# A change to a kernel

A Trainium2 kernel in Tile. Each change is traced through the code before it is run; then its result is given, and at the end why.

## The inputs

From the reference program:

~~~python
D_MODEL = 1024
BATCH = 1
SEQ = 2048
DEPTH = 1
HEAD_DIM = D_MODEL // 16
ATTN_HEADS = 6
ATTN_WIDTH = ATTN_HEADS * HEAD_DIM
ATTN_PATTERNS = ((128, 1), (512, 4), (2048, 16))
HEADS_PER_PATTERN = ATTN_HEADS // len(ATTN_PATTERNS)
CONV_GROUPS = 4
CONV_WIDTH = CONV_GROUPS * HEAD_DIM
CONV_TAPS = 31
LRU_HEADS = 6
LRU_WIDTH = LRU_HEADS * HEAD_DIM
LRU_CONV_TAPS = 4
LRU_C = 8.0
MIX_WIDTH = ATTN_WIDTH + CONV_WIDTH + LRU_WIDTH
D_FF = 4 * D_MODEL
RMS_EPS = 1e-6
LN_EPS = 1e-5
Q0 = 0
K0 = Q0 + ATTN_WIDTH
V0 = K0 + ATTN_WIDTH
CA0 = V0 + ATTN_WIDTH
CG0 = CA0 + CONV_WIDTH
LG0 = CG0 + CONV_WIDTH
LX0 = LG0 + LRU_WIDTH
IN_COLS = LX0 + LRU_WIDTH
kernel_name = "hymba_style_conv_dilattn_rglru_block"
_drawn_inputs = setup_inputs
def setup_inputs(seed: int = 0) -> dict:
    key = jax.random.key(seed)
    ks = jax.random.split(key, 20)
    n = jax.random.normal
    f32 = jnp.float32
    x = n(ks[0], (BATCH, SEQ, D_MODEL), f32)
    norm1_g = 1.0 + 0.02 * n(ks[1], (DEPTH, D_MODEL), f32)
    w_in = n(ks[2], (DEPTH, D_MODEL, IN_COLS), f32) * D_MODEL ** -0.5
    conv_dw_w = n(ks[3], (DEPTH, CONV_TAPS, CONV_WIDTH), f32) * CONV_TAPS ** -0.5
    conv_dw_b = 0.02 * n(ks[4], (DEPTH, CONV_WIDTH), f32)
    conv_ln_g = 1.0 + 0.02 * n(ks[5], (DEPTH, CONV_WIDTH), f32)
    conv_ln_b = 0.02 * n(ks[6], (DEPTH, CONV_WIDTH), f32)
    lru_conv_w = n(ks[7], (DEPTH, LRU_CONV_TAPS, LRU_WIDTH), f32) * LRU_CONV_TAPS ** -0.5
    lru_conv_b = 0.02 * n(ks[8], (DEPTH, LRU_WIDTH), f32)
    blk = LRU_WIDTH // LRU_HEADS
    lru_wa = n(ks[9], (DEPTH, LRU_HEADS, blk, blk), f32) * blk ** -0.5
    lru_ba = 0.02 * n(ks[10], (DEPTH, LRU_WIDTH), f32)
    lru_wx = n(ks[11], (DEPTH, LRU_HEADS, blk, blk), f32) * blk ** -0.5
    lru_bx = 0.02 * n(ks[12], (DEPTH, LRU_WIDTH), f32)
    a_c = jax.random.uniform(ks[13], (DEPTH, LRU_WIDTH), f32, 0.9, 0.999)
    a0 = a_c ** (1.0 / LRU_C)
    lru_lambda = jnp.log(a0) - jnp.log1p(-a0)
    w_out = n(ks[14], (DEPTH, MIX_WIDTH, D_MODEL), f32) * MIX_WIDTH ** -0.5
    norm2_g = 1.0 + 0.02 * n(ks[15], (DEPTH, D_MODEL), f32)
    w_up = n(ks[16], (DEPTH, D_MODEL, D_FF), f32) * D_MODEL ** -0.5
    w_down = n(ks[17], (DEPTH, D_FF, D_MODEL), f32) * D_FF ** -0.5
    final_g = 1.0 + 0.02 * n(ks[18], (D_MODEL,), f32)
    return {"x": x, "norm1_g": norm1_g, "w_in": w_in, "conv_dw_w": conv_dw_w, "conv_dw_b": conv_dw_b,
            "conv_ln_g": conv_ln_g, "conv_ln_b": conv_ln_b, "lru_conv_w": lru_conv_w, "lru_conv_b": lru_conv_b,
            "lru_wa": lru_wa, "lru_ba": lru_ba, "lru_wx": lru_wx, "lru_bx": lru_bx, "lru_lambda": lru_lambda,
            "w_out": w_out, "norm2_g": norm2_g, "w_up": w_up, "w_down": w_down, "final_g": final_g}
def setup_inputs(seed=0):
    import zlib
    import numpy as np
    out = dict(_drawn_inputs(seed))
    spreads = {}
    factors = {'norm1_g': 5.126,
     'conv_dw_b': 31.836,
     'conv_ln_g': 59.464,
     'conv_ln_b': 64.0,
     'lru_ba': 21.866,
     'lru_bx': 43.41,
     'norm2_g': 10.456,
     'final_g': 25.334,
     'lru_conv_b': 5.156}
    for name, (base, spread) in spreads.items():
        noise = np.random.default_rng([zlib.crc32(name.encode()), seed]).standard_normal(out[name].shape)
        drawn = base * np.exp(spread * noise) if base else spread * noise
        out[name] = __import__('jax').numpy.asarray(drawn.astype(out[name].dtype))
    for name, factor in factors.items():
        out[name] = (out[name] * factor).astype(out[name].dtype)
    return out
~~~

## The kernel

This version passes the check below. Parts that the changes do not touch are left out, as marked.

~~~python
import numpy as np
import concourse.bass as bass
import concourse.tile as tile
from concourse import mybir
F32 = mybir.dt.float32
F32R = mybir.dt.float32r
AF = mybir.ActivationFunctionType
OP = mybir.AluOpType
PSUM = bass.MemoryType.PSUM
P = 128
D = 1024
S = 2048
HS = 1024
NB = 512
KT = D // P
F = 4096
HD = 64
KH = KT // 2
TCKW = {"schedule_with_timeline_sim": False}
FT = F // P
NSET = FT // 2
MEAN = 256.0 / D
RMS_EPS = 1e-6
LN_EPS = 1e-5
TAPS = 31
LTAPS = 4
PATTERNS = ((128, 1), (512, 4), (2048, 16))
MASK = -1.0e30
LOW = -10_000_000
Q_T, K_T, V_T, CA_T, CG_T, LG_T, LX_T = 0, 3, 6, 9, 11, 13, 16
MIX_ORDER = [3, 4, 5, 6, 7, 0, 1, 2]
COLUMN_ORDER = ([11, 9, 12, 10, 0, 3, -1, 1, 4, 2, 5, 16, 13, 17, 14, 18, 15],
                [11, 9, 12, 10, 0, 3, 1, 4, 2, 5, 16, 13, 17, -1, 14, 18, 15])
VW = 3 * P
A11, A12, A22, S1, S2, S3, S4, A21 = range(8)
OUT_SHARE, UP_SHARE, DOWN_SHARE = 0.7, 1.0, 1.0
T_AT = ((2, 3), (16, 17), (8, 9), (10, 11), (12, 13), (14, 15))
S_AT = ((0, 1), (4, 5), (6, 7), (18, 19), (20, 21), (22, 23))
PRODUCTS = (1, 2, 7, 6, 4, 5, 3)
MOVING = {1: A11, 2: A12, 7: S3, 6: S2, 4: A22, 5: S1, 3: S4}
VEC = {}
# ... lines 42 to 47 left out
BX_AT = _n
VEC_N = _n + 3
CONST_N = 6 * 256 + P
def shape_constants():
# ... lines 52 to 54 left out
    j = np.arange(P)[None, :]
    for g, (window, dil) in enumerate(PATTERNS):
        if g < 2:
            prev, prev_ok = i + P - j, (i + P - j) <= window // dil
# ... lines 59 to 63 left out
        for h in range(2):
            s = slopes[2 * g + h]
            for n, (dist, ok) in enumerate(((prev, prev_ok), (own, own_ok))):
                bias = -s * (dil * dist).astype(np.float32)
                at = (2 * g + h) * 256 + n * P
# ... lines 69 to 71 left out
def body(tc, xt, w_in, w_v, w_out, w_up, w_down, vecs, lru_wa, lru_wx, consts, g_row, out, out_rows):
    nc = tc.nc
    pools = {}
    def pool(name, bufs, space=None, **kw):
        if space is not None:
            kw["space"] = space
        cm = tc.tile_pool(name=name, bufs=bufs, **kw)
        pools[name] = cm
        return cm.__enter__()
    def close(*names):
        for name in names:
            pools.pop(name).__exit__(None, None, None)
# ... lines 84 to 86 left out
    pool("edge", 1, side="right").tile([P, 8], F32, name="edge")
# ... lines 88 to 90 left out
    rounded = [(xa if i < 6 else xb).tile([P, 4 * HS], F32R, name=f"rounded{i}") for i in range(7)]
# ... lines 92 to 95 left out
    def X(i):
        return rounded[i // 4][:, i % 4 * HS:(i % 4 + 1) * HS]
    def ring(tiles):
        at = [0]
        def take():
            at[0] += 1
            return tiles[(at[0] - 1) % len(tiles)]
        return take
    slot = ring([X(i) for i in range(24)])
    wide_ring = ring([X(24 + i // 2)[:, i % 2 * NB:(i % 2 + 1) * NB] for i in range(8)])
    tmp_tile = ring([fp.tile([P, NB], F32, name=f"tmp{i}") for i in range(3)])
    raw_tile = ring([fp.tile([P, NB], F32, name=f"raw{i}") for i in range(5)])
    row_tile = ring([fp.tile([P, HS], F32, name=f"row{i}") for i in range(2)])
    def z_tile():
        return zp.tile([P, HS], F32, name="z", tag="Z")
    def wide_tile():
        return wp.tile([P, HS + 32], F32, name="wide", tag="W")
    def work(h):
        return wide_tile() if h == 0 else mtile()
    def mtile():
        return mp.tile([P, 544], F32, name="m", tag="M")
    def work_pair(h):
        if h == 0:
            t = wp.tile([P, HS + 32], F32R, name="wr", tag="W")
            return t[:, :NB], t[:, NB:HS]
        return tuple(mp.tile([P, 544], F32R, name="mr", tag="M")[:, :NB] for _ in range(2))
    taken = [0]
    def main_bank():
        taken[0] += 1
        return pm.tile([P, NB], F32, name="mm", tag="mm")
    def mix_bank():
        return px.tile([P, NB], F32, name="mb", tag="mb")
    def conv_bank():
        return pc.tile([P, NB], F32, name="cb", tag="cb")
    def low():
        return tc.high_priority(offset=LOW)
    def first():
        return tc.high_priority()
# ... lines 134 to 150 left out
    ident = cst.tile([P, P], F32, name="ident")
    ones_d = cst.tile([P, P], F32, name="ones_d")
    ones_cr = cst.tile([P, P], F32R, name="ones_cr")
    vec = cst.tile([P, VEC_N], F32, name="vec")
# ... lines 155 to 160 left out
    nc.vector.tensor_copy(warm[:, :NB].rearrange("p (j n) -> p j n", j=4), fill.unsqueeze(1).to_broadcast([P, 4, P]))
    warm_bank = conv_bank()
    for _ in range(9):
        nc.tensor.matmul(warm_bank, warm[:, :P], warm[:, :NB], start=True, stop=True)
    eps_r = cst.tile([P, 1], F32, name="eps_r")
    nc.gpsimd.memset(eps_r, RMS_EPS)
    eps_l = cst.tile([P, 1], F32, name="eps_l")
    nc.gpsimd.memset(eps_l, LN_EPS)
    rcol = [cst.tile([P, HS // P], F32, name=f"rcol{h}") for h in range(2)]
    root = cst.tile([P, 16], F32, name="root")
    first_sums = root[:, 8:12]
    splus = cst.tile([P, 16], F32, name="splus")
    stat = [cst.tile([P, 96], F32, name=f"stat{h}") for h in range(2)]
    ncol = [cst.tile([P, 48], F32, name=f"ncol{h}") for h in range(2)]
    def v(name, i=0, n=1):
        at = VEC[name][0] + i
        return vec[:, at:at + n]
    def setup():
        raw = wide_tile()[:, :3 * P]
        for m, w in enumerate((lru_wa, lru_wx)):
            for j in range(2):
                at = (m + j) % 2 * HD
# ... lines 183 to 185 left out
        split(raw, gh, gl)
        for part, a in enumerate((gh, gl)):
            nc.sync.dma_start(gates_w.rearrange("t p n -> p t n")[:, :, part * P:(part + 1) * P],
                              a.bitcast(F32).rearrange("p (t n) -> p t n", t=3))
        zero = cst.tile([P, 32], F32, name="zero")
# ... lines 191 to 213 left out
        for i in nc.cur_bb.bb.instructions[mark:]:
            if i.engine in late:
                tc.add_manual_dep(i, late[i.engine].name, mybir.DependencyInfo(
                    mybir.DependencyClass.NoSync, mybir.DependencyReason.DATA), reason="late")
    def split(raw, h, l, scale=None):
        if scale is None:
            nc.scalar.copy(h, raw)
            nc.vector.tensor_sub(l, raw, h.bitcast(F32))
        else:
            nc.scalar.activation(h, raw, AF.Copy, scale=scale)
            nc.vector.scalar_tensor_tensor(l, raw, scale, h.bitcast(F32), op0=OP.mult, op1=OP.subtract)
    def load_w(src, rest=None):
# ... lines 226 to 228 left out
        if rest is None:
            nc.sync.dma_start(raw, src)
            split(raw, h, l)
            return h, l
        def part(c, cast):
            nc.sync.dma_start(raw[:, c], src[:, c])
            cast(h[:, c], raw[:, c])
            nc.vector.tensor_sub(l[:, c], raw[:, c], h[:, c].bitcast(F32))
        part(slice(0, P), nc.vector.tensor_copy)
        rest.append(lambda: part(slice(P, n), nc.scalar.copy))
        return h, l
    def products(banks, w, n, a, first_, last_):
        wh, wl = w
        ah, al = a
        sl = slice(n * P, (n + 1) * P)
        for b, bank in enumerate(banks):
            cols = slice(b * NB, (b + 1) * NB)
            nc.tensor.matmul(bank, wh[:, sl], ah[:, cols], start=first_, stop=False)
        for b, bank in enumerate(banks):
            cols = slice(b * NB, (b + 1) * NB)
            nc.tensor.matmul(bank, wh[:, sl], al[:, cols], start=False, stop=False)
        for b, bank in enumerate(banks):
            cols = slice(b * NB, (b + 1) * NB)
            nc.tensor.matmul(bank, wl[:, sl], ah[:, cols], start=False, stop=last_)
    def sum_squares(sq, k, blk, src):
        cols = slice(blk * NB, (blk + 1) * NB)
        if k == 0:
            nc.scalar.activation(sq[:, cols], src, AF.Square)
        else:
            t = tmp_tile()
            if last_square[0] is None or k < 3:
                last_square[0] = nc.scalar.activation(t, src, AF.Square)
            else:
                nc.scalar.activation(t, src, AF.Square)
            nc.vector.tensor_add(sq[:, cols], sq[:, cols], t)
    def total(bank, ones, pair):
        h, l = pair
        with first():
            nc.tensor.matmul(bank, ones, h, start=True, stop=False)
            nc.tensor.matmul(bank, ones, l, start=False, stop=True)
    def quarter_mean(bank, pair):
        nc.tensor.matmul(bank, ones_cr, pair[0], start=True, stop=False)
        nc.tensor.matmul(bank, ones_cr, pair[1], start=False, stop=True)
# ... lines 272 to 284 left out
    def project(src, group, acts, nk, evac, hook=None):
        banks = [[main_bank() if i < 2 else mix_bank() for _ in range(2)] for i in range(len(group))]
        w = {}
        rest = None if len(acts) else []
        if not len(acts):
            acts.between = lambda: w.update({i: load_w(src(t, 0), rest) for i, t in enumerate(group)})
        for k in range(nk):
            while len(acts) < k + 1:
# ... lines 293 to 295 left out
            if rest and not k:
                for b in range(2):
                    cols = slice(b * NB, (b + 1) * NB)
                    for x, y in ((0, 0), (0, 1), (1, 0)):
                        for i in range(len(group)):
                            nc.tensor.matmul(banks[i][b], w[i][x][:, :P], acts[0][y][:, cols], start=x + y == 0, stop=False)
            for i, t in enumerate(group if k or rest is None else ()):
                if k % 4 == 0 and (k or i not in w):
                    w[i] = load_w(src(t, k // 4), None if k else rest)
# ... lines 305 to 309 left out
            while len(acts) < (min(k + 2, nk) if k < 4 else nk):
                acts.more()
        for i, t in enumerate(group):
            evac(t, banks[i])
    last_x = [None]
    late = {}
    last_square = [None]
    def inproj(h, after=None):
        sq = row_tile()
        class Acts(list):
            between = None
            def more(self):
# ... lines 322 to 345 left out
        def norm():
            for blk in range(2):
                cols = slice(blk * NB, (blk + 1) * NB)
                pair = [X((8 if h else 16) + i)[:, cols] for i in range(2)]
                split(sq[:, cols], *pair)
                bank = main_bank() if h else (mix_bank, conv_bank)[blk]()
                with first():
                    quarter_mean(bank, pair)
                    nc.scalar.activation(r1[:, cols], bank, AF.Sqrt, bias=eps_r, scale=MEAN)
                    nc.vector.reciprocal(r1[:, cols], r1[:, cols])
# ... lines 356 to 358 left out
        def evac(t, banks):
            z = z_tile()
            for b, bank in enumerate(banks):
                cols = slice(b * NB, (b + 1) * NB)
                r = r1[:, cols]
# ... lines 364 to 397 left out
        def project_v():
            if h == 0:
                with tc.issue_after(last_x[0].ins):
                    nc.sync.dma_start(ident, consts[:, 6 * 256:])
            nc.sync.dma_start(rscr[tok].rearrange("(a n) -> a n", a=1), r1[0:1, :])
            rows = raw_tile()[0:8, 0:P]
            nc.sync.dma_start(rows, rscr[tok].rearrange("(c p) -> c p", p=P))
            bank = (main_bank if h else conv_bank)()
            nc.tensor.transpose(bank[:, 0:HS // P], rows, ident[0:8, 0:8])
            nc.scalar.copy(rcol[h], bank[:, :HS // P])
            for c0 in range(0, HS // P, 4):
                banks = [main_bank()[:, :VW] for _ in range(4)]
                loaded = {}
                for k, part in [(k, half) for half in ((0, 1), (2, 3)) for k in range(2)] + [(k, range(4)) for k in range(2, KT)]:
                    if k not in loaded:
                        loaded[k] = load_w(w_v[k])
                    wh, wl = loaded[k]
                    ah, al = acts[k]
                    for i in part:
                        bank = banks[i]
                        c = slice((c0 + i) * P, (c0 + i + 1) * P)
                        nc.tensor.matmul(bank, ah[:, c], wh, start=k == 0, stop=False)
                        nc.tensor.matmul(bank, ah[:, c], wl, start=False, stop=False)
                        nc.tensor.matmul(bank, al[:, c], wh, start=False, stop=k == KT - 1)
                for i, bank in enumerate(banks):
                    c = c0 + i
                    if i % 2 == 0:
# ... lines 425 to 427 left out
                    nc.sync.dma_start(vscr[h * HS + c * P:h * HS + (c + 1) * P, :], o)
        for n, grp in enumerate(cols_):
            if grp[0] < 0:
                project_v()
# ... lines 432 to 439 left out
    def loads(h):
        return nc.gpsimd if h else nc.sync
    def stores(h):
        return nc.gpsimd if h else nc.sync
    def after_all(ins, earlier):
        for i in earlier:
            tc.add_manual_dep(ins, i.name, mybir.DependencyInfo(
                mybir.DependencyClass.NoSync, mybir.DependencyReason.DATA), reason="after")
    def conv_taps(t0, n, early, tiles=(0, 1)):
        tile_, q = wide_tile if early else mtile, nc.sync if early else nc.gpsimd
# ... lines 450 to 456 left out
        for k in range(TAPS):
            for t, u, a in zip(tiles, us, ys):
                w = v("conv_dw_w", t * TAPS + k)
                if k == 0:
# ... lines 461 to 466 left out
    def conv_norm(t0, yc, early):
# ... lines 468 to 475 left out
        yield 0
        bank = conv_bank()
        mark = len(nc.cur_bb.bb.instructions)
        total(bank, ones_cr, pair)
        if early:
            after_all(nc.cur_bb.bb.instructions[mark], ready)
        yield 0
        for a in yc:
# ... lines 484 to 494 left out
        yield 0
        bank = conv_bank()
        mark = len(nc.cur_bb.bb.instructions)
        total(bank, ones_cr, pair)
        if early:
            after_all(nc.cur_bb.bb.instructions[mark], ready)
        yield 0
        nc.scalar.activation(s, bank, AF.Sqrt, bias=eps_l)
        nc.vector.reciprocal(s, s)
        yield 3.3
        for t, a in enumerate(yc):
            nc.vector.tensor_mul(a, a, s)
            nc.scalar.activation(a, a, AF.Silu, scale=v("conv_ln_g", t), bias=v("conv_ln_b", t))
        yield 1.4
        for t, a in enumerate(yc):
            q.dma_start(mscr[3 + t][:, t0:t0 + NB], a)
        yield 0
    def conv_whole(t0, n, early):
        ys = yield from conv_taps(t0, n, early)
        for c in range(0, n, NB):
            yield from conv_norm(t0 + c, [a[:, c:c + NB] for a in ys], early)
    def conv_ahead(t0):
        a, = yield from conv_taps(t0, HS, True, (0,))
        nc.sync.dma_start(cscr, a)
    def conv_rest(t0):
        for c in range(0, HS, NB):
            other = mtile()[:, :NB]
            nc.gpsimd.dma_start(other, cscr[:, c:c + NB])
            a, = yield from conv_taps(t0 + c, NB, False, (1,))
            yield from conv_norm(t0 + c, [other, a], False)
    state = cst.tile([P, 3], F32, name="state")
    rows_asked = []
    def mtile_r():
        return mp.tile([P, 544], F32R, name="mr", tag="M")[:, :NB]
    def lru_mixer(h):
        n = HS if h == 0 else NB
        early, sigmoids = {}, []
        if h == 0:
            early = dict(enumerate(work_pair(h)))
            for t in early:
                loads(h).dma_start(early[t][:, :2 * P].bitcast(F32), gates_w[t])
        for t0 in range(h * HS, (h + 1) * HS, n):
            for t in range(3):
                x = work(h)
                if t in early:
                    gw = early[t]
                else:
                    gw = mtile_r()
                asked = loads(h).dma_start(x[:, :n + 3], lscr[t][:, t0 + 29:t0 + n + 32])
                if h == 0:
                    rows_asked.append(asked.ins)
                if t not in early:
                    loads(h).dma_start(gw[:, :2 * P].bitcast(F32), gates_w[t])
                u = work(h)[:, :n]
                if h:
                    yield 0
                    yield 0
                nc.vector.tensor_scalar(u, x[:, 0:n], v("lru_conv_w", t * LTAPS), v("lru_conv_b", t), op0=OP.mult, op1=OP.add)
                for k in range(1, LTAPS):
                    if k == 2:
                        yield 1.3
                    nc.vector.scalar_tensor_tensor(u, x[:, k:k + n], v("lru_conv_w", t * LTAPS + k), u, op0=OP.mult, op1=OP.add)
                yield 1.5
                r, i = work(h)[:, :n], work(h)[:, :n]
                split_, readies = [], []
                for c in range(0, n, NB):
                    mark = len(nc.cur_bb.bb.instructions)
                    split_.append(work_pair(h))
                    split(u[:, c:c + NB], *split_[-1])
                    readies.append(nc.cur_bb.bb.instructions[mark:])
                    yield 0.7
                    yield 0
                for c, (uh, ul) in zip(range(0, n, NB), split_):
                    gate_banks = conv_bank(), mix_bank()
                    heads = slice(0, HD), slice(HD, P)
                    with first():
                        for part, (y, to) in enumerate(((uh, 0), (ul, 0), (uh, 1))):
                            for j, (bank, jp) in enumerate(zip(gate_banks, heads)):
                                gate = nc.tensor.matmul(bank, gw[jp, to * P:(to + 1) * P], y[jp], start=part == 0, stop=part == 2)
                                if h == 0 and part + j:
                                    after_all(gate.ins, [last_gate])
                                last_gate = gate.ins
                                if h == 0 and part + j == 0:
                                    after_all(gate.ins, readies[c // NB] + sigmoids[-1:])
                    for j, (bank, jp) in enumerate(zip(gate_banks, heads)):
                        other = heads[1 - j]
                        nc.scalar.activation(r[jp, c:c + NB], bank[jp], AF.Sigmoid, bias=v("lru_ba", t)[jp])
                        nc.scalar.activation(i[jp, c:c + NB], bank[other], AF.Sigmoid, bias=vec[other, BX_AT + t:BX_AT + t + 1])
                        sigmoids.append(nc.cur_bb.bb.instructions[-1])
                    yield 0
                nc.vector.tensor_mul(u, u, i)
                gg = work(h)[:, :n]
                loads(h).dma_start(gg, gscr[t][:, t0:t0 + n])
                a = work(h)[:, :n]
                nc.scalar.activation(a, r, AF.Exp, scale=splus[:, 12 + t:13 + t])
                nc.scalar.activation(r, r, AF.Tanh, scale=splus[:, 9 + t:10 + t])
                yield 0.7
                nc.scalar.activation(i, a, AF.Square)
                nc.vector.scalar_tensor_tensor(r, i, 1.0, r, op0=OP.add, op1=OP.mult)
                nc.scalar.activation(r, r, AF.Sqrt)
                yield 0.7
                nc.vector.tensor_mul(u, u, r)
                init = 0.0 if t0 == 0 else state[:, t:t + 1]
                nc.vector.tensor_tensor_scan(i, a, u, init, OP.mult, OP.add)
                if t0 + n < S:
                    nc.vector.tensor_copy(state[:, t:t + 1], i[:, n - 1:n])
                yield 2.1
                nc.vector.tensor_mul(gg, gg, i)
                yield 0.7
                stores(h).dma_start(mscr[5 + t][:, t0:t0 + n], gg)
    def attn_loads(h):
        return nc.gpsimd
    def fetch_keys(h, g, bt, half):
        load = attn_loads(h).dma_start
        c0 = h * HS + bt * NB + half * 256
        back = (P, NB, HS)[g]
        own = slice(c0, c0 + 256)
        lead = 0 if c0 < back else P if g == 0 else 256
        width = lead + 256
        raw = mtile()[:, :NB]
        for a in range(2):
            ap = slice(a * HD, (a + 1) * HD)
            load(raw[ap, :].rearrange("p (j n) -> p j n", j=2), zscr[Q_T + g][:, own].rearrange("(j p) n -> p j n", j=2))
        lows = []
        for j in range(2 if lead else 1):
            kl = mtile_r()[:, :width if lead else NB]
            lows.append(kl)
            rows = slice(j * HD, (j + 1) * HD)
            for a in range(2):
# ... lines 624 to 650 left out
    def split_keys(raw, lows, vv, lead):
        qs = mtile_r()
        nc.scalar.copy(qs, raw)
        nc.vector.tensor_sub(qs[HD:, :], raw[HD:, :], qs[HD:, :].bitcast(F32))
        keys = []
        for kl in lows:
            kh = mtile_r()[:, :kl.shape[-1]]
            nc.scalar.copy(kh, kl.bitcast(F32))
            nc.vector.tensor_sub(kl, kl.bitcast(F32), kh.bitcast(F32))
            keys += [(kh, kl)] if lead else [(kh[:, j * 256:(j + 1) * 256], kl[:, j * 256:(j + 1) * 256]) for j in range(2)]
        return qs, keys, vv, lead
    def behind(ins, main):
        tc.add_manual_dep(ins, main.name, mybir.DependencyInfo(
            mybir.DependencyClass.Sync, mybir.DependencyReason.DATA), reason="pace")
    def mixers(h):
        if h:
            yield from attention(h)
            yield from combine(h)
            yield from conv_rest(HS)
            yield from lru_mixer(h)
        else:
            yield from attention(0)
            yield from conv_whole(0, HS, True)
            yield from lru_mixer(0)
            yield from combine(0)
    aside, chores, credit = [None], [], [0.0]
    def chore():
        if chores and next(chores[0], chores) is chores:
            chores.pop(0)
    mains, seen, settled = {}, [0], {}
    held_engines = (mybir.EngineType.PE, mybir.EngineType.DVE, mybir.EngineType.Activation)
    def attention(h):
        queued = []
        def chain(i):
            if queued:
                tc.add_manual_dep(i.ins, queued[-1].name, mybir.DependencyInfo(
                    mybir.DependencyClass.NoSync, mybir.DependencyReason.DATA), reason="chain")
            queued.append(i.ins)
        sets = [(g, bt, half) for g in range(3) for bt in range(2) for half in range(2)]
        t0 = h * HS
        def bias_of(g):
            b = mtile()[:, :NB]
            attn_loads(h).dma_start(b, consts[:, g * NB:(g + 1) * NB])
            return b
        bias = bias_of(0)
        if h == 0:
            behind(nc.cur_bb.bb.instructions[-1], last_square[0].ins)
        got = fetch_keys(h, *sets[0])
        yield 0
# ... lines 700 to 724 left out
        def run_done():
            if done:
                for f in done.pop(0):
                    f()
        def values():
            nonlocal ob
            if turned[0][2] == 0:
                ob = mix_bank()
            for g, bt, u, prev, before, own, p, vv in reversed(turned):
                sl = slice(u * P, (u + 1) * P)
                for at in ((0, before), (P, own)):
# ... lines 736 to 744 left out
            if u == 3:
                batch_end(g, bt, ob)
        for n, (g, bt, half) in enumerate(sets):
            for uu in range(2):
                u = half * 2 + uu
# ... lines 750 to 757 left out
                neg = ncol[h][:, 2 * unit:2 * unit + 2]
                s = conv_bank() if h else mix_bank()
                sb = mtile()[:, :NB]
                lo = 0 if prev else P
                for j in range(2):
                    sc = s[:, j * 256:(j + 1) * 256]
                    with first():
                        for i, kk in enumerate(keys[j]):
                            if prev and g:
                                kk = kk.rearrange("p (b n) -> p b n", b=2)[:, :, uu * P:(uu + 1) * P]
# ... lines 768 to 788 left out
                def turn(g=g, bt=bt, u=u, prev=prev, before=before, own=own, sb=sb, vv=vv):
                    pt = mix_bank()
                    with first():
                        for i in range(4):
                            if i % 2 or prev:
                                chain(nc.tensor.transpose(pt[:, i * P:(i + 1) * P], sb[:, i * P:(i + 1) * P], ident))
                    if prev:
                        nc.scalar.copy(sb, pt)
                    else:
                        for j in range(2):
                            nc.scalar.copy(sb[:, j * 256 + P:j * 256 + 256], pt[:, j * 256 + P:j * 256 + 256])
                    turned.append((g, bt, u, prev, before, own, sb, vv))
# ... lines 801 to 812 left out
    def store_stats(h, g):
        st = stat[h][:, 32 * g:32 * (g + 1)]
        dst = sscr[g][h * HS:(h + 1) * HS]
        if g == 0:
            stores(h).dma_start(dst.rearrange("(u p) f -> p u f", p=P), st.rearrange("p (u f) -> p u f", f=4))
        elif g == 1:
            stores(h).dma_start(dst.rearrange("(b s r) f -> s b r f", b=2, r=4), st.rearrange("p (b r f) -> p b r f", b=2, r=4))
        else:
            for e in range(2):
                stores(h).dma_start(dst.rearrange("(s u e) f -> e s u f", u=8, e=2)[e],
                                    st[e * HD:(e + 1) * HD].rearrange("p (u f) -> p u f", f=4))
    def combine(h):
# ... lines 825 to 836 left out
        for j in range(2):
            jp = slice(j * HD, (j + 1) * HD)
            nc.vector.tensor_copy(m[jp], both[jp, :, :, j])
            nc.vector.tensor_copy(l[jp], both[jp, :, :, 2 + j])
        def wide(a):
            return a.unsqueeze(1).to_broadcast([P, 3, 16])
# ... lines 843 to 853 left out
        for g in range(3):
            for j in range(2):
                sent = stores(h).dma_start(wscr[g][j, t0:t0 + HS].rearrange("(c w) -> c w", w=16), m[j * HD:(j + 1) * HD, g, :])
                if h == 0:
                    after_all(sent.ins, rows_asked)
        yield 0
        parts = [(b, g) for b in range(2) for g in range(3)]
        held = []
        def scale():
            c, g, w, o = held.pop(0)
            nc.vector.tensor_mul(o, o, w)
            return c, g, o
        for b, g in parts:
# ... lines 867 to 871 left out
            if h:
                for i in asked:
                    behind(i.ins, mains[mybir.EngineType.DVE])
            held.append((c, g, w, o))
            yield 0
# ... lines 877 to 885 left out
    def tick(share):
# ... lines 887 to 893 left out
        at = len(traced)
        cost = next(aside[0], None)
        for i in traced[at:]:
            if i.engine in held_engines and i.engine in mains:
                tc.add_manual_dep(i, mains[i.engine].name, mybir.DependencyInfo(
                    mybir.DependencyClass.NoSync, mybir.DependencyReason.DATA), reason="step")
        seen[0] = len(traced)
        if cost is None:
# ... lines 902 to 904 left out
    def hi(i):
        return X(i)[:, :NB]
    def lo(i):
        return X(i)[:, NB:]
    def f32(a):
        return a.bitcast(F32)
    def halves(raw, h, l):
        nc.scalar.copy(h, raw)
        nc.vector.tensor_sub(l, raw, f32(h))
    OPS = {A11: (0, 1, 8, 9), S2: (2, 24, 10, 11), S3: (3, 25, 12, 13), S1: (4, 5, 14, 15), A12: (6, 26, 16, 17),
           S4: (7, 27, 18, 19), A22: (20, 21, 22, 23)}
    ACTS = (16, 8)
    CHANNELS = (0, 4, 1, 5, 2, 6, 3, 7)
    def out_at(n):
        return 1 - n // 4 % 2, n % 4 + n // 8 * 4
    def act_load(h, m, n0, n1):
        i, t0 = ACTS[m] + n0, h * HS + m * NB
        k = MIX_ORDER[n0]
        dst = rounded[i // 4].rearrange("p (s b n) -> p s b n", s=4, b=2)[:, i % 4:i % 4 + n1 - n0, 1, :]
        nc.sync.dma_start(f32(dst), mscr[k:k + n1 - n0, :, t0:t0 + NB].rearrange("k p n -> p k n"))
    def act_split(m, n):
        i = ACTS[m] + n
        halves(f32(lo(i)), hi(i), lo(i))
    def out_pair(w, pairs):
        if w in (2, 3):
            return X(20 + 2 * w), X(21 + 2 * w)
        i = w % 4 * 2
        return pairs[i:i + 2]
    plain_w = {}
    def out_load(w, tile_):
        plain_w[w] = tile_
        nc.sync.dma_start(tile_, w_out[CHANNELS[w]])
    def out_split(w, pairs):
        wh, wl = out_pair(w, pairs)
        halves(plain_w.pop(w), wh, wl)
    def out_matmuls(n, pairs, banks, ks):
        m, w = out_at(n)
        wh, wl = out_pair(w, pairs)
        bank = banks[n % 4]
        b0 = ACTS[m]
        for k in ks:
            sl = slice(k * P, (k + 1) * P)
            nc.tensor.matmul(bank, wh[:, sl], hi(b0 + k), start=k == 0, stop=False)
            nc.tensor.matmul(bank, wh[:, sl], lo(b0 + k), start=False, stop=False)
            nc.tensor.matmul(bank, wl[:, sl], hi(b0 + k), start=False, stop=k == KT - 1)
    def out_first(pairs, tiles):
        out_load(0, tiles[0])
        out_load(1, tiles[1])
        for n0, n1 in ((0, 2), (2, 4), (4, 5), (5, 8)):
            act_load(0, 1, n0, n1)
        last_act = next(i for i in reversed(nc.cur_bb.bb.instructions) if i.engine == mybir.EngineType.Activation)
        with tc.issue_after(last_act):
            out_split(0, pairs)
            for n in range(KT):
                act_split(1, n)
            out_split(1, pairs)
    def out_second(h, tiles):
        out_load(2, tiles[0])
        out_load(3, tiles[1])
        for n0, n1 in ((0, 2), (2, 4), (4, 5), (5, 8)):
            act_load(h, 0, n0, n1)
    def low_tiles(h):
        lp = pool(f"low{h}", 1, side="right", reuse_waits="tile")
        wraw = lp.tile([P, 4 * NB], F32, name="wraw")
        more = [lp.tile([P, HS], F32R, name=f"pair{5 + i}") for i in range(3)]
        plain = lp.tile([P, 3 * NB], F32, name="low")
        twos = [lp.tile([P, HS], F32, name=f"two{i}") for i in range(5)]
        ones = [lp.tile([P, NB], F32, name=f"low{i}") for i in range(3)]
        both = [t[:, i * NB:(i + 1) * NB] for t in twos for i in range(2)]
        at = [wraw[:, i * NB:(i + 1) * NB] for i in range(4)] + [plain[:, i * NB:(i + 1) * NB] for i in range(3)]
        return wraw, plain, at + ones[:1] + both[:4] + ones[1:] + both[4:], more, twos
    class Weights:
        def __init__(self, wraw, plain, at, pairs):
            self.wraw, self.plain, self.at, self.pairs = wraw, plain, at, pairs
        def load(self, f):
            at = self.at
            nc.sync.dma_start(at[2], w_up[f][:, 2 * NB:3 * NB])
            nc.sync.dma_start(at[0], w_up[f][:, 0:NB])
            nc.sync.dma_start(at[4 + f % 2 * 2], w_up[f][:, NB:2 * NB])
        def sums(self, f):
            at, b22 = self.at, self.at[4 + f % 2 * 2]
            nc.vector.tensor_sub(at[3], at[2], at[0])
            nc.vector.tensor_sub(at[2], b22, at[2])
            nc.vector.tensor_sub(at[1], b22, at[3])
        def first(self):
            halves(self.wraw[:, :HS], self.pairs[0], self.pairs[1])
        def second(self):
            halves(self.wraw[:, HS:], self.pairs[2], self.pairs[3])
        def load_plain(self, f):
            nc.sync.dma_start(self.at[5], w_up[f][:, 3 * NB:])
        def before_fourth(self):
            nc.vector.tensor_sub(self.at[7], self.at[5], self.at[1])
        def plain_(self, f):
            halves(self.plain[:, f % 2 * NB:f % 2 * NB + HS], self.pairs[4], self.pairs[5])
        def fourth(self):
            halves(self.at[7], self.pairs[6][:, :NB], self.pairs[6][:, NB:])
        def of(self, i, f):
            if i == 4:
                return self.pairs[6][:, :NB], self.pairs[6][:, NB:]
            n, c = {1: (0, 0), 6: (0, 1), 7: (2, 0), 5: (2, 1)}.get(i, (4, (i + f + 1) % 2))
            return [self.pairs[n + j][:, c * NB:(c + 1) * NB] for j in range(2)]
    def sp_order():
        queued, mark = [], [len(nc.cur_bb.bb.instructions)]
        def in_order():
            for i in nc.cur_bb.bb.instructions[mark[0]:]:
                if i.engine == mybir.EngineType.SP:
                    if queued:
                        tc.add_manual_dep(i, queued[-1].name, mybir.DependencyInfo(
                            mybir.DependencyClass.NoSync, mybir.DependencyReason.DATA), reason="queue")
                    queued.append(i)
            mark[0] = len(nc.cur_bb.bb.instructions)
        return in_order
    def outproj(h, wts, banks, begun, twos):
        at, pairs = wts.at, wts.pairs
# ... lines 1019 to 1021 left out
        names = (A21, A22, S1, A11, A12)
        tiles = [dict(zip(names, [at[i] for i in where])) for where in (
            (0, 1, 2, 3, 4), (17 if h else 5, 6, 7, 13, 15), (11, 5, 9, 7, 13), (10, 8, 3, 15, 17))]
        def where(n):
            m, w = out_at(n)
            return m, CHANNELS[w], slice(h * HS + m * NB, h * HS + (m + 1) * NB)
        def residual(n):
            m, d, tok = where(n)
            nc.sync.dma_start(e_at[n % es], xt[d][:, tok])
# ... lines 1031 to 1065 left out
        for n in range(16):
# ... lines 1067 to 1073 left out
            if 1 <= n < 4:
# ... lines 1075 to 1077 left out
                for i in nc.cur_bb.bb.instructions[mark:]:
                    if i.engine in settled:
                        tc.add_manual_dep(i, settled[i.engine].name, mybir.DependencyInfo(
                            mybir.DependencyClass.NoSync, mybir.DependencyReason.DATA), reason="settled")
            if n == 12:
                for k in (2, 3):
# ... lines 1084 to 1104 left out
    def split_op(op, k, src):
        halves(src, hi(OPS[op][k]), lo(OPS[op][k]))
    def up(h, wts, banks, rest, prologue):
        sq, tiles = rest
        at = wts.at
        a_, b, d_ = banks[0], banks[1], banks[2:4]
        tile_ = ring(at[8:14])
        OF = {1: A11, 2: A12, 3: S4, 4: A22, 5: S1, 6: S2, 7: S3}
        def product(i, f, bank, fresh):
            wh, wl = wts.of(i, f)
            for k in range(KH):
                x = OPS[OF[i]][k]
                sl = slice(k * P, (k + 1) * P)
                kw = {} if fresh else {"skip_group_check": True}
                nc.tensor.matmul(bank, wh[:, sl], hi(x), start=fresh and k == 0, stop=False, **kw)
                nc.tensor.matmul(bank, wh[:, sl], lo(x), start=False, stop=False, **kw)
                nc.tensor.matmul(bank, wl[:, sl], hi(x), start=False, stop=k == KH - 1, **kw)
        def put(q, f, t):
            nc.sync.dma_start(fscr[h, q, f], t)
        def squared(t, src):
            with first():
                nc.scalar.activation(t, src, AF.Relu)
            nc.scalar.activation(t, t, AF.Square)
# ... lines 1128 to 1143 left out
        for f in range(NSET + 1):
            last = f == NSET - 1
            def extra(stage):
                if not f:
                    start_of(stage)
                elif last:
                    prologue(stage)
            if f < NSET:
                d = d_[f % 2]
                product(1, f, a_, True)
                with first():
                    nc.scalar.copy(b, a_)
                if not last:
                    wts.load(f + 1)
                extra(0)
# ... lines 1159 to 1189 left out
            for op, o, x, y, q in sums[2:]:
                op(o, x, y)
            if f and not last:
                wts.sums(f + 1)
                wts.first()
# ... lines 1195 to 1209 left out
            if not f:
                for m in range(2):
                    bank = conv_bank()
                    quarter_mean(bank, means[m])
                    nc.scalar.activation(sq[m], bank, AF.Identity, bias=eps_r, scale=MEAN)
                    nc.scalar.dma_start(nscr[h:h + 1, m * NB:(m + 1) * NB], sq[m][0:1, :])
            elif not last:
                wts.second()
            extra(3)
# ... lines 1219 to 1223 left out
            if not f:
                wts.sums(1)
                wts.first()
            if not last:
                wts.load_plain(f + 1)
            extra(4)
# ... lines 1230 to 1236 left out
            extra(5)
            if not last:
                wts.plain_(f + 1)
                wts.before_fourth()
# ... lines 1241 to 1246 left out
        def t_tiles(t):
            return [X(i) for i in T_AT[t % 6]]
        def s_tiles(g):
            return [X(i) for i in S_AT[g % 6]]
        def two(a):
            return a.rearrange("p (k n) -> p k n", k=2)
        def s_load(g):
            n, kp = divmod(g, 8)
            nc.sync.dma_start(two(f32(s_tiles(g)[1])),
                              fscr[h, MOVING[PRODUCTS[n]], 2 * kp:2 * kp + 2].rearrange("k p n -> p k n"))
        def s_split(g):
            sh, sl = s_tiles(g)
            halves(f32(sl), sh, sl)
        def t_load(t):
            n, kp = divmod(t, 8)
            i = PRODUCTS[n]
            def block(dst, a, b):
                rows = slice(16 * a + 2 * kp, 16 * a + 2 * kp + 2)
                nc.sync.dma_start(two(dst), w_down[rows, :, b * NB:(b + 1) * NB].rearrange("k p n -> p k n"))
            if i == 1:
                block(plain_t[t] if t in plain_t else second[t % 3], 0, 0)
            if i in (2, 7, 5):
                block(kept[kp], *{2: (1, 0), 7: (1, 1), 5: (0, 1)}[i])
            if i in (7, 6, 4, 5, 3):
                block(second[t % 3], *{7: (0, 1), 6: (0, 0), 4: (1, 0), 5: (0, 0), 3: (1, 1)}[i])
        def t_sum(t):
            n, kp = divmod(t, 8)
            i = PRODUCTS[n]
            if i in (7, 5):
                nc.vector.tensor_sub(kept[kp], kept[kp], second[t % 3])
            elif i == 6:
                nc.vector.tensor_add(kept[kp], kept[kp], second[t % 3])
            elif i == 4:
                nc.vector.tensor_sub(kept[kp], second[t % 3], kept[kp])
        def t_split(t):
            n, kp = divmod(t, 8)
            th, tl = t_tiles(t)
            halves(plain_t[t] if t in plain_t else second[t % 3] if n == 0 or PRODUCTS[n] == 3 else kept[kp], th, tl)
# ... lines 1285 to 1313 left out
    def down(h, steps, banks, hooks):
        s_load, s_split, s_tiles, t_load, t_sum, t_split, t_tiles, kept, second = steps
        lp = pool(f"early{h}", 1, reuse_waits="tile")
        kept.extend(lp.tile([P, HS], F32, name=f"kept{i}") for i in range(8))
        u = lp.tile([P, 4 * NB], F32, name="u")
        sp = pool(f"second{h}", 1, side="right", reuse_waits="tile")
        second.extend(sp.tile([P, HS], F32, name=f"second{i}") for i in range(3))
        rp = pool(f"late{h}", 1, side="right", reuse_waits="tile")
        mrow = rp.tile([P, HS], F32, name="mrow")
        z1, vv, z0 = (rp.tile([P, 4 * NB], F32, name=n) for n in ("z1", "v", "z0"))
        sq = {m: rp.tile([P, NB], F32, name=f"sum{m}") for m in (1, 0)}
        if h:
            g_rows, u_sq = (mtile()[:, :NB] for _ in range(2))
        tmps = [rp.tile([P, NB], F32, name=f"square{i}") for i in range(2)]
        def part(t, j):
            return t[:, j * NB:(j + 1) * NB]
        def tok(m):
            return slice(h * HS + m * NB, h * HS + (m + 1) * NB)
        def three(t):
            return t.rearrange("p (j n) -> p j n", j=4)
        def res_load(z, m, dh):
            nc.sync.dma_start(three(z), xscr[4 * dh:4 * dh + 4, :, tok(m)].rearrange("j p n -> p j n"))
        def res_scale(z, m):
            nc.vector.tensor_mul(three(z), three(z), mrow[:, m * NB:(m + 1) * NB].unsqueeze(1).to_broadcast([P, 4, NB]))
        def squares(m, z, fresh):
            for j in range(4):
                if fresh and j == 0:
                    nc.scalar.activation(sq[m], part(z, j), AF.Square)
                else:
                    t = tmps[j % 2]
                    nc.scalar.activation(t, part(z, j), AF.Square)
                    nc.vector.tensor_add(sq[m], sq[m], t)
                if j % 2:
                    yield
        def finish(m, zs, load=None):
# ... lines 1349 to 1351 left out
            for j in range(4):
                q = tmps[(j + 1) % 2]
                nc.scalar.activation(q, part(zs[-1], j), AF.Square)
                nc.vector.tensor_add(r, r, q)
                if j % 2:
# ... lines 1357 to 1359 left out
            yield
            bank = conv_bank()
            quarter_mean(bank, pair)
            if load is not None:
# ... lines 1364 to 1370 left out
        def scaled(m, zs):
            r = sq[m]
            for dh in (1, 0):
                for j in range(4):
                    d = 4 * dh + j
                    y = part(zs[dh], j)
                    nc.vector.scalar_tensor_tensor(y, y, v("final_g", d), r, op0=OP.mult, op1=OP.mult)
                    if j % 2:
                        yield
                        for q in (j - 1, j):
                            nc.gpsimd.dma_start(out[4 * dh + q][:, tok(m)], part(zs[dh], q))
        def turn(bank, z, c):
            for j in range(4):
                nc.tensor.transpose(bank[:, j * P:(j + 1) * P], z[:, j * NB + c * P:j * NB + (c + 1) * P], ident)
        kept_rows, begun_rows = [], []
        def last_aside(kp, x):
# ... lines 1387 to 1392 left out
            if (kp, x) in ((2, 1), (2, 3), (2, 7), (3, 5)):
                bank = mix_bank()
                turn(bank, vv, len(begun_rows))
                begun_rows.append(mtile()[:, :NB])
# ... lines 1397 to 1400 left out
            if kp == 1 and x % 2:
                j = x // 2
                nc.scalar.activation(part(u, j), part(u, j), AF.Copy, scale=v("final_g", j))
            elif (kp, x) == (3, 7):
                sums = conv_bank()
                for c in range(4):
                    nc.tensor.matmul(sums[:, c:c + 1], r[:, c * P:(c + 1) * P], ones_d[:, 0:1], start=True, stop=True)
                nc.scalar.copy(first_sums, sums[:, :4])
            elif kp in (4, 5, 6) and x == 4 or (kp, x) == (6, 7):
                c = len(kept_rows)
                kept_rows.append(mix_bank() if c < 3 else conv_bank())
                turn(kept_rows[c], u, c)
        def rows_done(c):
# ... lines 1414 to 1428 left out
        def ahead(g):
            mark = len(nc.cur_bb.bb.instructions)
            ahead_(g)
            if copied_out and g % 8 < 2:
                for i in nc.cur_bb.bb.instructions[mark:]:
                    if i.engine == mybir.EngineType.Activation and "DMA" not in type(i).__name__.upper():
                        after_all(i, copied_out[1:2])
            elif g % 8 == 2:
                copied_out.clear()
        def ahead_(g):
            for name, to, do in (("s load", 6, s_load), ("s split", 3, s_split), ("sum", 4, t_sum), ("split", 3, t_split), ("load", 6, t_load)):
                while upto[name] < min(g + to, 56):
                    do(upto[name])
                    upto[name] += 1
# ... lines 1443 to 1458 left out
        def evac(i, j):
            if i == 1:
                nc.scalar.copy(part(u, j), banks[j])
            elif i == 7:
                copied_out.append(nc.scalar.copy(part(vv, j), banks[j]).ins)
            elif i == 6:
                nc.vector.tensor_add(part(u, j), part(u, j), banks[j])
            else:
                z = {2: z0, 4: z1, 5: z0, 3: vv}[i]
                nc.vector.tensor_add(part(z, j), part(z, j), banks[j])
                if h and i == 5:
                    nc.vector.tensor_add(part(vv, j), part(vv, j), banks[j])
# ... lines 1471 to 1536 left out
        def again():
            nc.gpsimd.dma_start(three(z1), yscr[:, :, tok(0)].rearrange("j p n -> p j n"))
        return finish(0, (z1, vv), again)
    def run(gen):
        for _ in gen:
            pass
# ... lines 1543 to 1545 left out
    with tc.high_priority(offset=-1500):
        run(mixers(0))
    def left_pairs(h):
        bp = pool(f"pairs{h}", 1, reuse_waits="tile")
        return [bp.tile([P, HS], F32R, name=f"pair{i}") for i in range(5)]
    pairs = []
    def between(n):
        if n == 4:
            with tc.high_priority(offset=-1000):
                run(conv_ahead(HS))
        elif n == len(COLUMN_ORDER[1]) - 2:
            close("wide")
            pairs.extend(left_pairs(0))
            stage = pool("stage", 1, reuse_waits="tile")
            out_first(pairs, [stage.tile([P, HS], F32, name=f"stage{i}") for i in range(2)])
# ... lines 1561 to 1566 left out
    banks = [main.tile([P, NB], F32, name=f"bank{i}") for i in range(4)]
    banks = banks[taken[0] % 4:] + banks[:taken[0] % 4]
    begun = 0
    for h in range(2):
        wraw, plain, at, more, twos = low_tiles(h)
# ... lines 1572 to 1578 left out
        def hooks(kp):
# ... lines 1580 to 1582 left out
            elif h == 0 and kp == 1:
                close("early0")
                nb = pool("xb1", 1, reuse_waits="tile")
                rounded[6] = nb.tile([P, 4 * HS], F32R, name="rounded7")
# ... lines 1587 to 1625 left out
_LAUNCH = (("xt", (KT, P, S)), ("w_in", (16, P, KT * P)), ("w_v", (KT, P, VW)), ("w_out", (KT, P, KT * P)), ("w_up", (NSET, P, 4 * NB)),
           ("w_down", (FT, P, D)), ("vecs", (P, VEC_N)), ("lru_wa", (6, HD, HD)), ("lru_wx", (6, HD, HD)),
           ("consts", (P, CONST_N)), ("g_row", (1, NB)))
def kernel(**inputs):
# ... lines 1630 to 1632 left out
    def lhs(w, m):
        return w.reshape(KT, P, m, P).transpose(2, 1, 0, 3).reshape(m, P, KT * P)
    def chan(x):
        return x.reshape(-1, x.shape[-1] // P, P).transpose(2, 1, 0).reshape(P, -1)
# ... lines 1637 to 1652 left out
    args = [nc.dram_tensor(f"in_{n}", shape, F32, kind="ExternalInput").ap() for n, shape in _LAUNCH]
    out = nc.dram_tensor("out", (KT, P, S), F32, kind="ExternalOutput").ap()
    out_rows = nc.dram_tensor("out_rows", (NB // P, P, D), F32, kind="ExternalOutput").ap()
# ... lines 1656 to 1662 left out
~~~

## The check

Each version is built for the chip and then run in the instruction-level simulator with its race detector on. The run must end, and the outputs must be finite and agree with the reference within bounds. A version can fail by a data race, a semaphore race, a deadlock, NaN or inf, wrong values, a read of memory that it has not written, or a refusal by the build. The simulator fills memory that was never written with NaN and refuses most reads of bytes that still belong to an earlier tile. Tile gives a tile its slot at its first write; tiles of one tag take their slots in the order in which the code first writes them, while other ready work may be reordered; a deadlock over slots is found when the kernel is built. The race detector takes semaphore waits and drains, with what follows from them, as order. Queue order serves between TensorE's matmuls and transposes, except in the row-tile case below; on another engine it does not order a compute instruction's write after an earlier compute instruction's read, whatever the distance. It also counts as data races, when nothing orders them, two engines on one PSUM bank and 32-partition quadrant, reads included; two matmuls from different row tiles of one tiling mode into one bank and quadrant; and two Pool instructions in which different Q7 cores both read or both write the same 16 partitions, the cores being counted from each operand's start partition. A wait on an engine's compute instruction covers its earlier compute instructions. Most reads of SBUF or PSUM bytes last written under another tensor's name are refused, padding included.

## Change 1, to the kernel above

~~~diff
--- before.py
+++ after.py
@@ -565,17 +565,17 @@
                     yield 0.7
                     yield 0
                 for c, (uh, ul) in zip(range(0, n, NB), split_):
-                    gate_banks = conv_bank(), mix_bank()
+                    gate_banks = conv_bank(), mix_bank() if h else conv_bank()
                     heads = slice(0, HD), slice(HD, P)
                     with first():
                         for part, (y, to) in enumerate(((uh, 0), (ul, 0), (uh, 1))):
                             for j, (bank, jp) in enumerate(zip(gate_banks, heads)):
                                 gate = nc.tensor.matmul(bank, gw[jp, to * P:(to + 1) * P], y[jp], start=part == 0, stop=part == 2)
-                                if h == 0 and part + j:
-                                    after_all(gate.ins, [last_gate])
-                                last_gate = gate.ins
                                 if h == 0 and part + j == 0:
-                                    after_all(gate.ins, readies[c // NB] + sigmoids[-1:])
+                                    after_all(gate.ins, readies[c // NB])
+                                    for last in sigmoids[-1:]:
+                                        tc.add_manual_dep(gate.ins, last.name, mybir.DependencyInfo(
+                                            mybir.DependencyClass.Sync, mybir.DependencyReason.DATA), reason="bank")
                     for j, (bank, jp) in enumerate(zip(gate_banks, heads)):
                         other = heads[1 - j]
                         nc.scalar.activation(r[jp, c:c + NB], bank[jp], AF.Sigmoid, bias=v("lru_ba", t)[jp])
~~~

### Trace

1. Hunk, line by line.
   - `gate_banks` becomes `conv_bank(), mix_bank() if h else conv_bank()`. The conditional binds tighter than the comma, so h=1 keeps (cb, mb) and h=0 gets (cb, cb). Tags touched: "cb" and "mb".
   - The `after_all(gate.ins, [last_gate])` chain and `last_gate` go.
   - The first gate keeps its NoSync edges on `readies[c // NB]`.
   - Its NoSync edge on `sigmoids[-1:]` becomes a Sync edge.

2. Trips at h=0: n = 1024, one t0 = 0, t = 0..2, c = 0 and 512, hence six units. Each unit has 3 parts × 2 heads = 6 matmuls and 4 sigmoids. At h=1, n = 512, t0 = 1024 and 1536, six units, with bank choice unchanged. The removed edges and the new one are all guarded by h == 0, so h=1 keeps its behaviour.

3. How many slots has "cb"? The pool lines are left out. Four banks show in `bank{i}`, which leaves at most four for "mb" and "cb". Both one and two or more slots must therefore be tried.

4. One slot, first unit. The trace order is p0j0, p0j1, p1j0, p1j1, p2j0, p2j1, then the sigmoids of j=0, then those of j=1. p0j0 takes the slot. p0j1 is the first write of the second tile and needs the first released. Does the release need anything behind p0j1? Accessors of the first tile are p0j0, p1j0, p2j0 and the j=0 sigmoids `bank[jp]` and `bank[other]`. None reads the second tile.

5. Does an edge force p1j0 behind p0j1, closing a cycle? In the old text `after_all(gate.ins, [last_gate])` did exactly that; it is removed. p1j0 and p2j0 are other ready work and may go ahead of the blocked p0j1. The j=0 sigmoids follow, the slot frees, and the three j=1 matmuls run. First writes within the tag remain in code order.

6. Middle unit, t = 1, c = 512: p0j0 needs the preceding unit's second tile released, so it waits for that unit's j=1 sigmoids. The new Sync edge names the last of those, the `i` activation recorded from `instructions[-1]`. It was traced earlier, so the edge points backward. In the last unit, t = 2, c = 512, the same holds. In the first unit `sigmoids[-1:]` is empty and the loop adds nothing.

7. Two slots: both tiles are live and the six matmuls may be interleaved, p0j0 first. Each bank's accumulation stays p0, p1, p2, because all three touch the same bank and Tile tracks write after write; `start` is on p0 and `stop` on p2.

8. Row tiles: j=0 reads partitions 0–63, j=1 reads 64–127, so they are different row tiles. The Trainium skill's PSUM page says two such writes into one bank at once collide. Could removal of the chain expose that? With two slots, the tiles are separate banks. With one, p0j1 follows the release: p2j0 → j=0 sigmoids → p0j1 carries real cross-engine waits. Between units the j=1 sigmoids stand between writers in the same manner. With more slots, a reused slot also has its readers in between.

9. Sigmoids against matmuls: ScalarE reading one bank while TensorE writes the other is legal. With one slot the release wait separates them. Tile guards the bank of each tile.

10. Data order without the chain: the matmuls read `uh`, `ul` and `gw`, written by `split` and the DMA. Those are tracked read-after-write, so p1j1 and its like need no manual edge. NoSync edges gave only schedule order.

11. `add_manual_dep(gate.ins, last.name, ... Sync ...)` has the form used in `behind`; `last` is a raw instruction, as `after_all` already used with `.name`. `last_gate` has no other user in `lru_mixer`, which is printed in full.

12. One other "cb" user, `conv_norm`, runs before `lru_mixer(0)` in `mixers`. No yield falls between gates and sigmoids, so no foreign "cb" write is traced inside a unit. "mb" loses six tiles at h=0, which frees slots only. The tick, settled and pool lines are partly left out; the printed edges all run to earlier instructions.

13. Weighing: values, shapes and PSUM space are unchanged. The riskiest new access is p0j1 into a second "cb" tile, possibly in a sole slot; removal of the `last_gate` chain closes it, since p1j0 and p2j0 no longer depend on p0j1. The residual danger is a slot deadlock at build. The forecast is a pass.

Verdict before the run: it passes the check (chance of passing: 77 in 100).

### Result

The version passed the check.

## Why change 1 passed

A near version deadlocked:

~~~text
DeadlockException: Deadlock detected!
Tile cb_2400 (needed by I-2403, InstMatmult from kernel.py::573) is waiting for a slot of tag 'cb' (without tag= or offset=, a tile's tag is its name) of pool 'pconv' (bufs=1); all of that tag's slots are held by cb_2401.
If the tiles on a line above must be live at the same time, raise bufs= for their tag or give some of them another tag.
  line 1656, in kernel: with tile.TileContext(nc, **TCKW) as tc:
~~~

From that version to this one:

~~~diff
--- before.py
+++ after.py
@@ -570,11 +570,11 @@
                     with first():
                         for part, (y, to) in enumerate(((uh, 0), (ul, 0), (uh, 1))):
-                            for j, (bank, jp) in enumerate(reversed(list(zip(gate_banks, heads)))):
+                            for j, (bank, jp) in enumerate(zip(gate_banks, heads)):
                                 gate = nc.tensor.matmul(bank, gw[jp, to * P:(to + 1) * P], y[jp], start=part == 0, stop=part == 2)
-                                if h == 0 and part + j:
-                                    after_all(gate.ins, [last_gate])
-                                last_gate = gate.ins
                                 if h == 0 and part + j == 0:
-                                    after_all(gate.ins, readies[c // NB] + sigmoids[-1:])
+                                    after_all(gate.ins, readies[c // NB])
+                                    for last in sigmoids[-1:]:
+                                        tc.add_manual_dep(gate.ins, last.name, mybir.DependencyInfo(
+                                            mybir.DependencyClass.Sync, mybir.DependencyReason.DATA), reason="bank")
                     for j, (bank, jp) in enumerate(zip(gate_banks, heads)):
                         other = heads[1 - j]
~~~

Both gate tiles at h=0 now come from tag `cb`, and the message gives its pool `bufs=1`. The second tile can be written only after the first is released, that is after p0j0, p1j0, p2j0 and the two sigmoids reading that bank. The pair must therefore run one bank after the other.

The easiest break was the interleaved chain `after_all(gate.ins, [last_gate])`, which put p1j0 behind p0j1. With one slot, p0j1 waits for the first tile's release, which needs p1j0: a cycle. That chain is gone. The remaining edges on the first gate point to earlier splits and the previous unit's last sigmoid.

The near version kept the chain and walked the banks with `reversed(list(zip(gate_banks, heads)))`. Its message shows cb_2400 waiting while cb_2401 holds the only slot. Likely cb_2401 is the second tile of the pair, written first under the reversal; the chain then put its next matmul behind the blocked write to cb_2400. The run changes three things at once: the bank order, the chain, and the edge on the last sigmoid, which goes from NoSync to Sync. By the code, the chain alone closes a cycle in either bank order; the forward order with the chain is not run.

The deciding rule is Tile's slot rule, given with the check, and `bufs=1` comes from the message.

On a chip. No chip run of this version is shown, and a pass in the simulator leaves that open.

The trace in hindsight. The forecast was right. Steps 4 and 5 decided it: the one-slot case, and p1j0 free of p0j1 once the chain is removed. The near version's message settles step 3's open count: `cb` has one slot, so step 7's two-slot case does not arise. Step 12 holds for the unit: in the printed loop no yield falls between gates and sigmoids, so no foreign `cb` write is traced inside it. Recounted: 2 values of c × 3 of t gives six units, 3 × 2 six matmuls, four sigmoids. Steps 3 and 12 leaned on left-out pool and tick lines.

To carry over. When two tiles alternating in one loop are moved to the same tag, check the slot count against every manual order edge: with one slot, an edge that interleaves their writers closes a cycle.
